# A change to a kernel

A Trainium2 kernel in raw Bass. Each change is traced through the code before it is run; then its result is given, and at the end why.

## The inputs

From the reference program:

~~~python
D_MODEL = 1024
BATCH = 1
SEQ = 512
DEPTH = 2
N_MIXERS = 2
N_A_LAYERS = (DEPTH + 1) // 2
N_B_LAYERS = DEPTH // 2
CONV_KERNEL = 31
POOL_WINDOWS = (2, 4, 8, 16)
N_POOL_GROUPS = len(POOL_WINDOWS)
POOL_GROUP_DIM = D_MODEL // N_POOL_GROUPS
D_FF = ((8 * D_MODEL // 3 + 127) // 128) * 128
FFN_CONV_KERNEL = 3
RMS_EPS = 1e-6
LN_EPS = 1e-5
kernel_name = "hybrid_conformerconv_msnpool_convffn"
_drawn_inputs = setup_inputs
def setup_inputs(seed: int = 0) -> dict:
    key = jax.random.key(seed)
    ks = jax.random.split(key, 24)
    f32 = jnp.float32
    D, G, Cg = D_MODEL, N_POOL_GROUPS, POOL_GROUP_DIM
    nrm = lambda k, shape, sc: jax.random.normal(k, shape, f32) * sc
    gain = lambda k, shape: 1.0 + 0.05 * jax.random.normal(k, shape, f32)
    return {
        "x": jax.random.normal(ks[0], (BATCH, SEQ, D), f32),
        "norm_mix": gain(ks[1], (DEPTH, D)),
        "norm_ffn": gain(ks[2], (DEPTH, D)),
        "conv_w_pw1": nrm(ks[3], (N_A_LAYERS, D, 2 * D), D ** -0.5),
        "conv_b_pw1": nrm(ks[4], (N_A_LAYERS, 2 * D), 0.02),
        "conv_w_dw": nrm(ks[5], (N_A_LAYERS, CONV_KERNEL, D), CONV_KERNEL ** -0.5),
        "conv_b_dw": nrm(ks[6], (N_A_LAYERS, D), 0.02),
        "conv_ln_g": gain(ks[7], (N_A_LAYERS, D)),
        "conv_ln_b": nrm(ks[8], (N_A_LAYERS, D), 0.02),
        "conv_w_pw2": nrm(ks[9], (N_A_LAYERS, D, D), D ** -0.5),
        "conv_b_pw2": nrm(ks[10], (N_A_LAYERS, D), 0.02),
        "pool_w": nrm(ks[11], (N_B_LAYERS, G, Cg, Cg), Cg ** -0.5),
        "pool_b": nrm(ks[12], (N_B_LAYERS, D), 0.02),
        "pool_scale": gain(ks[13], (N_B_LAYERS, D)),
        "ffn_w_up": nrm(ks[14], (DEPTH, D, 2 * D_FF), D ** -0.5),
        "ffn_w_dw": nrm(ks[15], (DEPTH, FFN_CONV_KERNEL, D_FF), FFN_CONV_KERNEL ** -0.5),
        "ffn_b_dw": nrm(ks[16], (DEPTH, D_FF), 0.02),
        "ffn_w_down": nrm(ks[17], (DEPTH, D_FF, D), D_FF ** -0.5),
        "final_norm": gain(ks[18], (D,)),
    }
def setup_inputs(seed=0):
    import zlib
    import numpy as np
    out = dict(_drawn_inputs(seed))
    spreads = {}
    factors = {'conv_b_pw1': 4.253,
     'conv_ln_b': 5.035,
     'conv_b_pw2': 3.193,
     'pool_b': 4.289,
     'ffn_b_dw': 4.644}
    for name, (base, spread) in spreads.items():
        noise = np.random.default_rng([zlib.crc32(name.encode()), seed]).standard_normal(out[name].shape)
        drawn = base * np.exp(spread * noise) if base else spread * noise
        out[name] = __import__('jax').numpy.asarray(drawn.astype(out[name].dtype))
    for name, factor in factors.items():
        out[name] = (out[name] * factor).astype(out[name].dtype)
    return out
~~~

## The kernel

This version passes the check below. Parts that the changes do not touch are left out, as marked.

~~~python
import concourse.bass as bass
from concourse import mybir
from contextlib import ExitStack
P = 128
D = 1024
T = 512
FF = 2816
KD = D // P
KF = FF // P
UNIT = 8 * 2 * P
PART = UNIT // 4
PARTS = 4
# ... lines 13 to 20 left out
HT = T // 2
# ... lines 22 to 25 left out
LN_EPS = 1e-5
DEPTH = 2
PW1_STEPS = 4
PW2_STEPS = 2
UP_STEPS = KF // 2
DOWN_STEPS = KD
PLAIN = 3
# ... lines 33 to 39 stand in the diff
PRODUCTS = len(ORDER)
PLACE = {product: n for n, product in enumerate(ORDER)}
RING = 4
TURNS = ((1, None), (5, None), (None, 0), (6, None), (None, 1), (3, None), (None, 2), (7, None), (None, 3),
         (2, None), (None, 4), (4, None), (None, 5), (None, 6), (None, 7))
MIXED = {5: 0, 6: 1, 7: 2, 4: 3}
M_PW1 = 0
# ... lines 47 to 52 left out
DRAINED_PW1, DRAINED_UP = 0, (PW1_STEPS, PW1_STEPS + PLAIN)
# ... lines 54 to 93 left out
def build(nc, x_in, vecs, ident_in, band_in, w_pw1, w_pw2, w_up, w_down, w_pool, out):
    f32, f32r = mybir.dt.float32, mybir.dt.float32r
    ALU, ACT = mybir.AluOpType, mybir.ActivationFunctionType
    MUL, ADD, SUB = ALU.mult, ALU.add, ALU.subtract
    ctx = ExitStack()
    with ctx:
# ... lines 100 to 124 left out
        u_hi = place("u_hi", [P, EARLY, T], f32r)
        U_LO = at[0]
        u_lo = place("u_lo", [P, KF, T], f32r)
        u_sum = place("u_sum", [P, KF, T], f32, U_LO)
        SIDE_AT = at[0]
# ... lines 130 to 135 left out
        w_raw = [place(f"w_raw{s}", [P, UNIT], f32) for s in range(2)]
# ... lines 137 to 156 left out
        as_is = [place(f"as_is{n}", [P, 2, 2, KH, HT], f32r, SIDE_AT + 32768 + 16384 * n) for n in range(2)]
        as_is_whole = [place(f"as_is_whole{n}", [P, 2, 2, KH, HT], f32, SIDE_AT + 32768 + 16384 * n) for n in range(2)]
# ... lines 159 to 199 left out
        bank = [ctx.enter_context(nc.psum_tensor(f"bank{b}", [P, T], f32)) for b in range(8)]
# ... lines 201 to 211 left out
        drained = sems("drained", 4)
# ... lines 213 to 235 left out
        u_rounded, u_split = sems("u_rounded"), sems("u_split")
# ... lines 237 to 241 left out
        corner_added, edge_added, gate_used = sem("corner_added"), sem("edge_added"), sems("gate_used")
        late_rounded, late_split = sem("late_rounded"), sem("late_split")
        h_scaled, mixed_added, mixed_rounded, mixed_split = sem("h_scaled"), sem("mixed_added"), sem("mixed_rounded"), sem("mixed_split")
        as_is_rounded, as_is_split = sem("as_is_rounded"), sem("as_is_split")
# ... lines 246 to 258 left out
        def as_f32(ap):
            return ap.bitcast(f32)
# ... lines 261 to 268 left out
        def raw_block(half, tile):
            return w_raw[0][:, half * UNIT_HALF:(half + 1) * UNIT_HALF].rearrange("p (k t c) -> p k t c", k=KH, t=2)[:, :, tile, :]
        def step_of(layer, i):
            return FAST * layer + i - PLAIN
        def job(layer, i, n):
            return step_of(layer, i) * PRODUCTS + n
        def u_high(k):
            return u_hi[:, k, :] if k < EARLY else late_hi[:, k - EARLY, :]
# ... lines 277 to 288 left out
        def _(sp):
            def load_x(n, first, last):
                sp.dma_start(x_res[:, first:last, :], x_in[:, first:last, :]).then_inc(x_loaded[n], 16)
# ... lines 292 to 304 left out
            def load_step(source, first, m, columns):
                for s in range(2):
                    sp.wait_ge(w_split[s], m)
                    sp.dma_start(w_raw[s][:, 0:columns], source[first + s]).then_inc(raw_loaded[s], 16)
# ... lines 309 to 315 left out
            load_step(w_pw2, 0, M_PW2, UNIT)
# ... lines 317 to 320 left out
            load_step(w_pw2, 2, M_PW2 + 1, UNIT)
            for layer in range(DEPTH):
                if layer == 1:
                    for t in range(2):
                        sp.wait_ge(gate_used[t], FAST)
                    sp.dma_start(band_raw[:, :], band_in).then_inc(band_loaded, 16)
                    load_step(w_pool, 0, M_POOL, POOL_UNIT)
                for i in range(PLAIN):
                    load_step(w_up, 2 * i + 2 * UP_STEPS * layer, M_UP[layer] + i, UNIT)
                for i in range(PLAIN, UP_STEPS):
                    before, source = step_of(layer, i), 2 * (i + UP_STEPS * layer)
# ... lines 332 to 340 left out
                    for u in range(2):
# ... lines 342 to 345 left out
                        sp.dma_start(w_raw[u][:, UNIT_HALF:UNIT], w_up[source + u][:, UNIT_HALF:UNIT]).then_inc(far_loaded[u], 16)
# ... lines 347 to 350 left out
                sp.dma_start(w_raw[1][:, 0:DOWN_UNIT], w_down[1 + 2 * DOWN_STEPS * layer]).then_inc(raw_loaded[1], 16)
                with sp.Fori(1, DOWN_STEPS) as e:
                    load_step(w_down, 2 * e + 2 * DOWN_STEPS * layer, M_DOWN[layer] + e, DOWN_UNIT)
            for h in range(2):
                for c in range(0, KD, 1 + h):
                    sp.wait_ge(out_ready, KD // 2 * h + c // 2 + 1)
                    sp.dma_start(out[:, c, h * HT:(h + 1) * HT], out_sb[:, c, h * HT:(h + 1) * HT]).then_inc(out_stored, 16)
# ... lines 358 to 367 stand in the diff
            nc.gpsimd.memset(ones[:, :], 1.0).then_inc(consts_set, 1)
            nc.gpsimd.memset(mean_w[:, :], NEAR_SCALE / D).then_inc(consts_set, 1)
            nc.gpsimd.memset(eps[:, 0:1], RMS_EPS).then_inc(consts_set, 1)
            nc.gpsimd.memset(eps[:, 1:2], LN_EPS).then_inc(consts_set, 1)
            nc.gpsimd.memset(act_in[:, :, 0:2], 0.0).then_inc(consts_set, 1)
            nc.gpsimd.memset(glu[:, :, 0:PAD], 0.0).then_inc(consts_set, 1)
# ... lines 374 to 384 left out
            def split(s, m):
                pool.wait_ge(w_rounded[s], m + 1)
                nc.gpsimd.tensor_tensor(w_lo[s][:, :], w_raw[s][:, :], as_f32(w_hi[s][:, :]), SUB).then_inc(w_split[s], 1)
            def split_even(n):
                pool.wait_ge(even_rounded, n + 1)
                nc.gpsimd.tensor_tensor(even_lo[:, n, :, :], by_phase(glu_even[:, n % 2, :]), as_f32(even_hi[:, n, :, :]), SUB).then_inc(even_split, 1)
            def build_lo(n):
                nc.gpsimd.tensor_tensor(block_lo[:, n * ENTRIES:(n + 1) * ENTRIES, :], quad_mask[:, :].unsqueeze(1).broadcast_to([P, ENTRIES, QUAD]),
                                        as_f32(tap_lo[:, n, :]).unsqueeze(2).broadcast_to([P, ENTRIES, QUAD]), MUL).then_inc(lo_built, 1)
# ... lines 394 to 400 left out
            nc.gpsimd.tensor_tensor(tap_lo[:, :, :], tap_pad[:, :, :, :].rearrange("p n i h -> p n (i h)"), as_f32(tap_hi[:, :, :]), SUB).then_inc(taps_split, 1)
# ... lines 402 to 431 left out
            for t in range(2):
                pool.wait_ge(side_added, 2 * (SIDE_TAPS - 2) + t + 1)
                nc.gpsimd.tensor_tensor(side_sum[t], side_sum[t], near_mean, SUB).then_inc(side_centred, 1)
            for c in range(3):
                nc.gpsimd.tensor_tensor(conv_out[:, c, :], conv_out[:, c, :], near_mean, SUB).then_inc(dev_early, 1)
# ... lines 437 to 445 left out
            split(1, M_PW2)
            add_parts(1)
            add_square(3)
            add_parts(2)
            pool.wait_ge(conv_added, 3)
            nc.gpsimd.tensor_tensor(dev_sq[:, 6, :], conv_out[:, 6, :], conv_out[:, 6, :], MUL).then_inc(sixth_squared, 1)
# ... lines 452 to 459 stand in the diff
            nc.gpsimd.tensor_tensor(up_lo[:, :], w_raw[0][:, :], as_f32(up_hi[:, :]), SUB).then_inc(w_split[0], 1)
            plain = band[:, 0:len(WINDOWS) * BAND].rearrange("p (g c) -> p g c", g=len(WINDOWS))
# ... lines 462 to 469 stand in the diff
        @block.scalar
        def _(act):
            def round_unit(s, m, columns):
                act.wait_ge(raw_loaded[s], 16 * (m + 1))
                act.wait_ge(unit_done[s], m)
                nc.scalar.activation(w_hi[s][:, 0:columns], w_raw[s][:, 0:columns], ACT.Copy).then_inc(w_rounded[s], 1)
            def round_x(c, norm, s_index, t, hi=h_hi):
                act.wait_ge(summed, s_index)
                nc.scalar.activation(sq[:, t, :], chunk(x_res, c), ACT.Square).then_inc(squared, 1)
                if norm is not None:
                    nc.scalar.activation(chunk(hi, c), chunk(x_res, c), ACT.Copy, scale=col(norm, c)).then_inc(h_rounded, 1)
# ... lines 481 to 484 left out
            nc.scalar.activation(warm[:, :], eps[:, 0:1], ACT.Copy)
# ... lines 486 to 488 left out
            def round_in(c):
                act.wait_ge(x_loaded[(0, 1, 2, 2, 3, 3, 4, 4)[c]], 16)
                nc.scalar.activation(h_hi[:, c, :], x_res[:, c, :], ACT.Copy, scale=col("mix0", c)).then_inc(h_rounded, 1)
            def round_part(n):
                act.wait_ge(part_loaded[n] if n < PARTS - 1 else raw_loaded[0], 16)
                at_part = slice(n * PART, (n + 1) * PART)
                nc.scalar.activation(w_hi[0][:, at_part], w_raw[0][:, at_part], ACT.Copy).then_inc(part_rounded if n < PARTS - 1 else w_rounded[0], 1)
# ... lines 496 to 504 left out
            nc.scalar.activation(w_hi[1][:, :], w_raw[1][:, :], ACT.Copy).then_inc(w_rounded[1], 1)
            for c in range(2, KD):
                square_in(c)
            round_unit(0, M_PW1 + 1, UNIT)
# ... lines 509 to 513 left out
            def read_spread(n, dst):
                act.wait_ge(spread_mm, n + 1)
                nc.scalar.activation(dst[:, :], bank[BANK_SUM][:, :], ACT.Copy).then_inc(spread_read, 1)
            def tap_columns():
                act.wait_ge(taps_loaded, 16)
                for n, c in enumerate(CONV_TILES):
                    for h in range(PARTS_OF_TAPS):
                        at, n_taps = COL["w_dw"] + c * TAPS + h * HALF_TAPS, min(HALF_TAPS, TAPS - h * HALF_TAPS)
                        nc.scalar.activation(tap_pad[:, n, 1:1 + n_taps, h], par[:, at:at + n_taps], ACT.Copy).then_inc(taps_copied, 1)
                act.wait_ge(ident_loaded, 16)
                for q in range(QUADS):
                    nc.scalar.activation(quad_mask[quad(q), :], ident[quad(q), quad(q)], ACT.Copy).then_inc(mask_set, 1)
                act.wait_ge(taps_copied, PARTS_OF_TAPS * len(CONV_TILES))
                act.wait_ge(mask_set, QUADS)
                nc.scalar.activation(tap_hi[:, :, :], tap_pad[:, :, :, :].rearrange("p n i h -> p n (i h)"), ACT.Copy).then_inc(taps_rounded, 1)
            def build_hi(first, last):
                for c in range(first, last):
                    block = nc.scalar.activation(block_hi[:, :, c], tap_pad[:, :, :, :].rearrange("p n i h -> p (n i h)"), ACT.Copy, scale=quad_mask[:, c:c + 1])
                if last == QUAD:
                    block.then_inc(hi_built, 1)
            def set_bias(q):
                source = par[quad(q), COL["b_dw"]:COL["b_dw"] + KD].rearrange("p (a b) -> p a b", a=2)[:, :, 2:4]
                for p in range(PHASES):
                    nc.scalar.activation(bias_out[quad(PARTS_OF_TAPS * p), q, :].rearrange("p (a b) -> p a b", a=2), source, ACT.Copy).then_inc(bias_set, 1)
            def sigmoid(i):
                for t in range(2):
                    act.wait_ge(drained[2 + t], DRAINED_PW1 + i + 1)
                    nc.scalar.activation(gate[:, t, :], gate[:, t, :], ACT.Sigmoid, bias=col("b_pw1", KD + 2 * i + t)).then_inc(gate_ready[t], 1)
            def round_even(n):
                act.wait_ge(glu_done[n % 2], CONV_TILES[n] // 2 + 1)
                nc.scalar.activation(even_hi[:, n, :, :], by_phase(glu_even[:, n % 2, :]), ACT.Copy).then_inc(even_rounded, 1)
# ... lines 545 to 558 left out
            round_unit(1, M_PW1 + 1, UNIT)
            sigmoid(0)
            build_hi(0, 8)
            round_unit(0, M_PW1 + 2, UNIT)
            build_hi(8, 24)
            sigmoid(1)
            round_unit(1, M_PW1 + 2, UNIT)
# ... lines 566 to 570 left out
            round_unit(0, M_PW1 + 3, UNIT)
            sigmoid(2)
            round_unit(1, M_PW1 + 3, UNIT)
            act.wait_ge(bias_set, QUADS * PHASES)
            drain_conv(0)
            for k in range(SIDE_TAPS):
                for t in range(2):
# ... lines 578 to 582 left out
                    nc.scalar.activation(side_product[t] if k else side_sum[t], glu[:, 2 + t, at_tap:at_tap + T], ACT.Copy, scale=col("w_dw", (4 + t) * TAPS + at_tap)).then_inc(side_ready, 1)
            round_unit(0, M_PW2, UNIT)
# ... lines 585 to 587 left out
            nc.scalar.activation(near_r[:, :], bank[BANK_MEAN][:, :], ACT.Copy).then_inc(near_copied, 1)
            round_unit(1, M_PW2, UNIT)
# ... lines 590 to 608 left out
            nc.scalar.activation(delta_tok[:, :], bank[BANK_DEV][:, 0:T:P], ACT.Copy, scale=1.0 / D).then_inc(delta_copied, 1)
# ... lines 610 to 613 left out
            def swish(c, tokens, n):
# ... lines 615 to 617 left out
                nc.scalar.activation(v_hi[:, c, tokens], conv_out[:, c, tokens], ACT.Copy).then_inc(v_rounded, 1)
            for half in range(2):
                swish(0, slice(half * HT, (half + 1) * HT), half + 1)
            for c in range(1, KD):
                swish(c, slice(0, T), c + 2)
            def pw2_step(j, next_m):
                for s in range(2):
# ... lines 625 to 628 left out
                    round_unit(s, next_m, UNIT)
# ... lines 630 to 634 left out
            def silu(layer, i, t):
                act.wait_ge(conv3_done[t], UP_STEPS * layer + i + 1)
                nc.scalar.activation(y[:, t, :], y[:, t, :], ACT.Silu).then_inc(silu_done[t], 1)
            def plain_step(layer, i):
                m, f = M_UP[layer], DRAINED_UP[layer]
                if 0 < i < PLAIN - 1:
                    round_unit(0, m + i + 1, UNIT)
# ... lines 642 to 670 stand in the diff
                slot_free(act, layer, i, n)
                if product in (1, 2, 4):
                    act.wait_ge((near_loaded if product == 1 else far_loaded)[0], 16 * step)
                    source = raw_block(0 if product == 1 else 1, 1 if product == 4 else 0)
                else:
                    act.wait_ge({5: sum1, 6: sum2, 7: sum3, 3: sum4}[product], step)
                    source = ring_sum[slot][:, :, :]
                nc.scalar.activation(ring_hi[slot][:, :, :], source, ACT.Copy).then_inc(op_rounded, 1)
            def round_gate(layer, i, half):
                step, at_half = step_of(layer, i), slice(half * UNIT_HALF, (half + 1) * UNIT_HALF)
                act.wait_ge((far_loaded if half else near_loaded)[1], 16 * (step + 1))
                if i == PLAIN:
                    act.wait_ge(unit_done[1], M_UP[layer] + PLAIN)
                else:
                    act.wait_ge(gate_done, 2 * step - 1 + half)
                nc.scalar.activation(w_hi[1][:, at_half], w_raw[1][:, at_half], ACT.Copy).then_inc(gate_rounded, 1)
            def copy_first(layer, i):
                act.wait_ge(product_done, job(layer, i, PLACE[1]) + 1)
                if step_of(layer, i):
                    act.wait_ge(edge_added, step_of(layer, i))
                nc.scalar.activation(first_two[:, 0:HT], bank[BANK_LOW][:, 0:HT], ACT.Copy).then_inc(first_copied, 1)
            def copy_fifth(layer, i):
                act.wait_ge(product_done, job(layer, i, PLACE[5]) + 1)
                if step_of(layer, i):
                    act.wait_ge(corner_added, step_of(layer, i))
                nc.scalar.activation(fifth, bank[BANK_EDGE][:, HT:T], ACT.Copy).then_inc(fifth_copied, 1)
            def copy_second(layer, i):
                act.wait_ge(product_done, job(layer, i, PLACE[6]) + 1)
                nc.scalar.activation(first_two[:, HT:T], bank[BANK_LOW][:, 0:HT], ACT.Copy).then_inc(second_copied, 1)
            def copy_low(layer, i):
                act.wait_ge(product_done, job(layer, i, PLACE[4]) + 1)
                act.wait_ge(conv3_done[1], UP_STEPS * layer + i)
# ... lines 703 to 709 stand in the diff
                if i > PLAIN:
                    silu(layer, i - 1, 1)
                    round_gate(layer, i, 1)
                copy_first(layer, i)
                copy_fifth(layer, i)
                round_op(layer, i, PLACE[7])
                round_op(layer, i, PLACE[2])
                copy_second(layer, i)
                round_op(layer, i, PLACE[4])
# ... lines 719 to 721 left out
                else:
                    round_op(layer, i + 1, PLACE[1])
                    round_op(layer, i + 1, PLACE[5])
                    round_gate(layer, i + 1, 0)
                    round_op(layer, i + 1, PLACE[6])
# ... lines 727 to 732 left out
                if last:
                    act.wait_ge(product_done, FAST * (layer + 1) * PRODUCTS)
                    round_unit(0, M_DOWN[layer], DOWN_UNIT)
# ... lines 736 to 739 left out
                if not last:
                    round_op(layer, i + 1, PLACE[3])
                else:
# ... lines 743 to 746 left out
                    round_unit(1, M_DOWN[layer], DOWN_UNIT)
                    for c in range(14, LATE):
                        round_late(layer, c)
            def round_band():
                act.wait_ge(band_loaded, 16)
                nc.scalar.activation(band[:, :], band_raw[:, :], ACT.Copy).then_inc(band_rounded, 1)
            def down_step(layer, j, columns):
                m = M_DOWN[layer]
                for t in range(2):
                    if columns[t] == POOL_UNIT:
                        round_band()
                    round_unit(0, m + 2 * j + t + 1, columns[t])
                    act.wait_ge(x_updated, X_DOWN[layer] + 2 * j + t + 1)
                    round_x(2 * j + t, "mix1" if layer == 0 else None, S_DOWN[layer] + 2 * j + t, t)
                    round_unit(1, m + 2 * j + t + 1, columns[t])
                    if layer == 1:
                        nc.scalar.activation(chunk(x_res, 2 * j + t), chunk(x_res, 2 * j + t), ACT.Copy, scale=col("final", 2 * j + t)).then_inc(final_scaled, 1)
            for layer in range(DEPTH):
                if layer == 1:
                    act.wait_ge(raw_loaded[0], 16 * (M_UP[1] + 1))
                    act.wait_ge(unit_done[1], M_POOL)
                    nc.scalar.activation(up_hi[:, :], w_raw[0][:, :], ACT.Copy).then_inc(w_rounded[0], 1)
# ... lines 769 to 772 left out
                    for group in range(len(WINDOWS)):
                        if group == 3:
                            plain = band[:, 0:len(WINDOWS) * BAND].rearrange("p (g c) -> p g c", g=len(WINDOWS))
                            nc.scalar.activation(band_first[:, :, START:2 * P], as_f32(plain[:, :, P + START:3 * P]), ACT.Copy).then_inc(first_rounded, 1)
                        for j in range(BLOCKS):
                            act.wait_ge(map_mm, BLOCKS * group + j // 2 * 2 + 2)
                            nc.scalar.activation(map_hi[:, j, group * GROUP:(group + 1) * GROUP], map_bank(group, j), ACT.Copy, scale=root_tok[:, j:j + 1]).then_inc(map_rounded, 1)
                    for c in range(KD):
                        act.wait_ge(x_updated, X_POOL + c + 1)
                        nc.scalar.activation(f_hi[:, c, :], x_res[:, c, :], ACT.Copy, scale=col("ffn1", c)).then_inc(h_rounded, 1)
                        nc.scalar.activation(pool_sq[:, c, :], x_res[:, c, :], ACT.Square).then_inc(squared, 1)
                        if c == 3:
                            round_unit(1, M_UP[1], UNIT)
                round_unit(0, M_UP[layer] + 1, UNIT)
# ... lines 787 to 802 left out
                else:
                    m = M_DOWN[1] + 2 * j + 1
                    round_unit(0, m, DOWN_UNIT)
# ... lines 806 to 808 left out
                    nc.scalar.activation(x_res[:, 2 * j, :], x_res[:, 2 * j, :], ACT.Copy, scale=col("final", 2 * j)).then_inc(final_scaled, 1)
            act.wait_ge(summed, S_DOWN[1] + KD - 1)
            for h in range(2):
                act.wait_ge(half_updated, h + 1)
                nc.scalar.activation(sq[:, 1, h * HT:(h + 1) * HT], x_res[:, KD - 1, h * HT:(h + 1) * HT], ACT.Square).then_inc(half_squared, 1)
                nc.scalar.activation(x_res[:, KD - 1, h * HT:(h + 1) * HT], x_res[:, KD - 1, h * HT:(h + 1) * HT], ACT.Copy, scale=col("final", KD - 1)).then_inc(final_scaled, 1)
# ... lines 815 to 820 left out
        def _(dve):
            V = nc.vector
            def split_unit(s, m, columns):
                dve.wait_ge(w_rounded[s], m + 1)
                V.tensor_tensor(w_lo[s][:, 0:columns], w_raw[s][:, 0:columns], as_f32(w_hi[s][:, 0:columns]), SUB).then_inc(w_split[s], 1)
            def clear_sums():
                V.memset(sumsq[:, :], 0.0).then_inc(summed, 1)
            def split_x(c, norm, h_index, q_index, s_index, t, hi=h_hi, lo=h_lo):
                if norm is not None:
                    dve.wait_ge(h_rounded, h_index + 1)
                    V.scalar_tensor_tensor(chunk(lo, c), chunk(x_res, c), col(norm, c), as_f32(chunk(hi, c)), MUL, SUB).then_inc(h_split, 1)
# ... lines 832 to 840 left out
            def split_in(c):
                dve.wait_ge(x_loaded[(0, 1, 2, 2, 3, 3, 4, 4)[c]], 16)
                dve.wait_ge(h_rounded, H_IN + c + 1)
                V.scalar_tensor_tensor(h_lo[:, c, :], x_res[:, c, :], col("mix0", c), as_f32(h_hi[:, c, :]), MUL, SUB).then_inc(h_split, 1)
            def split_part(n):
# ... lines 846 to 850 left out
                V.tensor_tensor(w_lo[0][:, at_part], w_raw[0][:, at_part], as_f32(w_hi[0][:, at_part]), SUB).then_inc(part_split if n < PARTS - 1 else w_split[0], 1)
# ... lines 852 to 880 left out
            V.tensor_tensor(pool_shift[:, :], col("pool_b", 0, KD), col("pool_s", 0, KD), MUL).then_inc(pool_vecs, 1)
            for group, w in enumerate(WINDOWS):
                V.tensor_scalar(pool_gain[:, 2 * group:2 * group + 2], col("pool_s", 2 * group, 2), 1.0 / w, None, MUL).then_inc(pool_vecs, 1)
            def taps(n, first=0, last=TAPS):
                for k in range(first, last):
                    for t in range(2):
                        c, acc = 2 * SUM_PAIRS[n] + t, bank[BANKS_ACC[t]][:, :]
                        src, w = glu[:, 2 * n + t, k:k + T], col("w_dw", c * TAPS + k)
                        if k:
                            dve.wait_ge(tap_step[t], TAPS * n + k + (n == 1 and k >= CENTRED_AT))
                            V.scalar_tensor_tensor(acc if k < TAPS - 1 - n * SIDE_TAPS else conv_out[:, c, :], src, w, acc, MUL, ADD).then_inc(tap_step[t], 1)
                        else:
# ... lines 893 to 895 left out
                            V.tensor_scalar(acc, src, w, col("b_dw", c), MUL, ADD).then_inc(tap_step[t], 1)
# ... lines 897 to 902 left out
            def drain_gate(i):
                for t in range(2):
                    dve.wait_ge(unit_done[0], M_PW1 + i + 1)
                    V.tensor_tensor(gate[:, t, :], bank[BANKS_PW1[i][0] + t][:, :], rms[:, :], MUL).then_inc(drained[2 + t], 1)
            def scale_val(i):
                for t in range(2):
                    val = bank[BANKS_PW1[i][1] + t][:, :]
                    dve.wait_ge(unit_done[1], M_PW1 + i + 1)
                    V.tensor_tensor(val, val, rms[:, :], MUL).then_inc(drained[t], 1)
            def multiply(i):
                for t in range(2):
                    dve.wait_ge(gate_ready[t], i + 1)
                    dve.wait_ge(drained[t], DRAINED_PW1 + i + 1)
# ... lines 916 to 919 left out
                    V.scalar_tensor_tensor(dst, bank[BANKS_PW1[i][1] + t][:, :], col("b_pw1", 2 * i + t), gate[:, t, :], ADD, MUL).then_inc(glu_done[t], 1)
# ... lines 921 to 950 left out
            V.scalar_tensor_tensor(var_bank, var_tok[:, :], -1.0, var_bank, MUL, ADD).then_inc(var_step, 1)
# ... lines 952 to 955 left out
            def centre(c):
                V.tensor_tensor(conv_out[:, c, :], conv_out[:, c, :], bank[BANK_DELTA][:, :], SUB).then_inc(centred, 1)
# ... lines 958 to 963 left out
            V.tensor_tensor(conv_out[:, 0, 0:HT], conv_out[:, 0, 0:HT], bank[BANK_HALF][:, 0:HT], MUL).then_inc(normed, 1)
            centre(1)
            dve.wait_ge(spread_mm, 1)
            V.tensor_tensor(conv_out[:, 0, HT:T], conv_out[:, 0, HT:T], bank[BANK_SUM][:, HT:T], MUL).then_inc(normed, 1)
            for c in range(1, KD):
                dve.wait_ge(centred, c + 1)
                V.tensor_tensor(conv_out[:, c, :], conv_out[:, c, :], bank[BANK_SUM][:, :], MUL).then_inc(normed, 1)
# ... lines 971 to 973 left out
            for j in range(PW2_STEPS):
                for s in range(2):
# ... lines 976 to 982 left out
                    split_unit(s, M_PW2 + j + 1, UNIT)
            def conv_rest(layer, i, t):
                w, done = COL["ffn_dw"] + 4 * (layer * KF + 2 * i + t), UP_STEPS * layer + i + 1
                dve.wait_ge(tap2_done[t], done)
                V.scalar_tensor_tensor(y[:, t, :], act_in[:, t, 1:1 + T], par[:, w + 1:w + 2], y[:, t, :], MUL, ADD).then_inc(tap1_done[t], 1)
                dve.wait_ge(tap1_done[t], done)
                V.scalar_tensor_tensor(y[:, t, :], act_in[:, t, 0:T], par[:, w:w + 1], y[:, t, :], MUL, ADD).then_inc(conv3_done[t], 1)
            def plain_step(layer, i):
                m = M_UP[layer]
                for t in range(2):
                    dve.wait_ge(unit_done[0], m + i + 1)
# ... lines 994 to 1038 stand in the diff
                n = MIXED[product]
                dve.wait_ge(mixed_rounded, 4 * layer + n + 1)
                dve.wait_ge(mixed_added, 4 * (layer + 1))
                V.tensor_tensor(mixed[n][:, 1, :, :], mixed_whole[n][:, :, :], as_f32(mixed[n][:, 0, :, :]), SUB).then_inc(mixed_split, 1)
            def add_weights(layer, i, product):
                n, step = PLACE[product], step_of(layer, i)
                slot_free(dve, layer, i, n)
                dst, one, two = [ring_sum[job(layer, i, m) % RING][:, :, :] for m in (n, PLACE[5], PLACE[6])]
                if product == 5:
                    dve.wait_ge(near_loaded[0], 16 * (step + 1))
                    dve.wait_ge(far_loaded[0], 16 * (step + 1))
                    V.tensor_tensor(dst, raw_block(0, 1), raw_block(1, 1), ADD).then_inc(sum1, 1)
                if product == 6:
                    dve.wait_ge(sum1, step + 1)
                    V.tensor_tensor(dst, one, raw_block(0, 0), SUB).then_inc(sum2, 1)
                if product == 3:
                    dve.wait_ge(sum2, step + 1)
                    V.tensor_tensor(dst, raw_block(1, 0), two, SUB).then_inc(sum4, 1)
                if product == 7:
                    V.tensor_tensor(dst, raw_block(0, 0), raw_block(0, 1), SUB).then_inc(sum3, 1)
            def split_op(layer, i, product):
                n = PLACE[product]
                slot, step = job(layer, i, n) % RING, step_of(layer, i)
                dve.wait_ge(op_rounded, job(layer, i, n) + 1)
                if product == 5:
                    dve.wait_ge(sum2, step + 1)
                if product == 6:
                    dve.wait_ge(sum4, step + 1)
                source = {1: raw_block(0, 0), 2: raw_block(1, 0), 4: raw_block(1, 1)}.get(product, ring_sum[slot][:, :, :])
                V.tensor_tensor(ring_lo[slot][:, :, :], source, as_f32(ring_hi[slot][:, :, :]), SUB).then_inc(op_split, 1)
            def split_gate(layer, i, half):
# ... lines 1070 to 1083 stand in the diff
                V.tensor_tensor(u_sum[:, 2 * i + t, :], gate_bank(i, t)[:, :], y[:, t, :], MUL).then_inc(gate_used[t], 1)
            def fast_step(layer, i):
                last, after = i == UP_STEPS - 1, step_of(layer, i) + 1
                if i > PLAIN:
                    use_gate(layer, i - 1, 0)
                    split_gate(layer, i, 1)
                    use_gate(layer, i - 1, 1)
                add_weights(layer, i, 7)
                split_op(layer, i, 7)
                split_op(layer, i, 2)
                split_op(layer, i, 4)
                dve.wait_ge(product_done, job(layer, i, PLACE[7]) + 1)
                dve.wait_ge(fifth_copied, after)
                if not last:
                    split_op(layer, i + 1, 1)
                V.tensor_tensor(act_in[:, 1, 2 + HT:2 + T], bank[BANK_LOW][:, 0:HT], fifth, ADD).then_inc(corner_added, 1)
                if not last:
                    add_weights(layer, i + 1, 5)
# ... lines 1102 to 1104 left out
                if not last:
                    add_weights(layer, i + 1, 6)
                    split_op(layer, i + 1, 5)
                    split_gate(layer, i + 1, 0)
# ... lines 1109 to 1111 left out
                else:
                    add_weights(layer, i + 1, 3)
                    split_op(layer, i + 1, 6)
                conv_rest(layer, i, 1)
                if not last:
                    split_op(layer, i + 1, 3)
# ... lines 1118 to 1137 left out
            for layer in range(DEPTH):
                if layer == 1:
# ... lines 1140 to 1143 left out
                    def split_maps(group):
                        for j in range(BLOCKS):
                            dve.wait_ge(map_rounded, BLOCKS * group + j // 2 * 2 + 2)
                            at_group = slice(group * GROUP, (group + 1) * GROUP)
                            V.scalar_tensor_tensor(map_lo[:, j, at_group], map_bank(group, j), root_tok[:, j:j + 1], as_f32(map_hi[:, j, at_group]), MUL, SUB).then_inc(map_split, 1)
                    def split_updated(c):
                        dve.wait_ge(h_rounded, H_POOL + c + 1)
                        V.scalar_tensor_tensor(f_lo[:, c, :], x_res[:, c, :], col("ffn1", c), as_f32(f_hi[:, c, :]), MUL, SUB).then_inc(h_split, 1)
                    def update(c):
# ... lines 1153 to 1157 left out
                        V.scalar_tensor_tensor(start_sum[:, 0:w - 1], src[:, 0:w - 1], float(w), inv_count[:, 0:w - 1], MUL, MUL).then_inc(start_scaled, 1)
                        dve.wait_ge(start_scaled, c + 1)
                        V.scalar_tensor_tensor(x_res[:, c, 0:w - 1], start_sum[:, 0:w - 1], gain, x_res[:, c, 0:w - 1], MUL, ADD).then_inc(start_added, 1)
                        dve.wait_ge(start_added, c + 1)
                        V.scalar_tensor_tensor(x_res[:, c, w - 1:T], src[:, w - 1:T], gain, x_res[:, c, w - 1:T], MUL, ADD).then_inc(x_updated, 1)
# ... lines 1163 to 1174 left out
                    split_unit(1, M_UP[1], UNIT)
# ... lines 1176 to 1190 left out
                for t in range(2):
                    dve.wait_ge(gate_used[t], FAST * (layer + 1))
# ... lines 1193 to 1197 left out
            for h in range(2):
# ... lines 1199 to 1205 left out
                for c in range(0, KD, 2):
                    V.tensor_tensor(out_sb[:, c:c + 2, at_half], x_res[:, c:c + 2, at_half], bank[BANKS_LAST[h][2]][:, at_half].unsqueeze(1).broadcast_to([P, 2, HT]), MUL).then_inc(out_ready, 1)
        @block.tensor
        def _(pe):
            M = nc.tensor
# ... lines 1211 to 1224 left out
            def wait_drained(banks, count):
                for b in banks:
                    pe.wait_ge(drained[b], count)
# ... lines 1228 to 1230 left out
            def h_chunks(first, at_once):
                def before(k):
                    if k == 0 or k >= at_once:
                        pe.wait_ge(h_split, first + max(k + 1, at_once))
# ... lines 1235 to 1380 left out
            def first_pw2():
                for s in range(2):
                    pe.wait_ge(w_split[s], M_PW2 + 1)
                for half in range(2):
                    at_half = slice(half * HT, (half + 1) * HT)
                    pe.wait_ge(v_rounded, half + 1)
# ... lines 1387 to 1416 left out
            def plain_step(layer, i):
                h = h_chunks(H_PW2, 6) if layer == 0 else h_chunks(H_POOL, 2)
                for s in range(2):
                    wait_drained((2 * s, 2 * s + 1), DRAINED_UP[layer] + i)
# ... lines 1421 to 1424 left out
            def product(layer, i, which):
                step, n = step_of(layer, i), PLACE[which]
                slot = job(layer, i, n) % RING
                if i == PLAIN:
                    if which in MIXED:
                        pe.wait_ge(mixed_split, 4 * layer + MIXED[which] + 1)
                    else:
                        pe.wait_ge(as_is_split, 2 * layer + (1 if which == 1 else 2))
# ... lines 1433 to 1445 left out
                half = slice(HT, T) if which in (5, 3) else slice(0, HT)
                dst = bank[BANK_LOW if which in (1, 6, 7, 4) else BANK_EDGE][:, half]
                if which in MIXED:
                    hi, lo = [mixed[MIXED[which]][:, part, :, :] for part in range(2)]
                else:
                    at, tokens = {1: (0, 0), 2: (1, 0), 3: (1, 1)}[which]
                    hi, lo = [as_is[at][:, tokens, part, :, :] for part in range(2)]
                for k in range(KH):
# ... lines 1454 to 1456 left out
                    last = M.matmul(dst, b, hi[:, k, :], start=False, stop=which in (2, 3, 4) and k == KH - 1, skip_group_check=True)
                last.then_inc(product_done, 1)
            def gate_chunk(layer, i, k):
                step = step_of(layer, i)
                if k == 0:
                    if i == PLAIN:
                        pe.wait_ge(as_is_split, 2 * (layer + 1))
                    if i == PLAIN + 1:
                        wait_drained((2, 3), DRAINED_UP[layer] + PLAIN)
                    if step > 1:
                        for t in range(2):
                            pe.wait_ge(gate_used[t], step - 1)
                if k % KH == 0:
                    pe.wait_ge(gate_split, 2 * step + k // KH + 1)
                hi, lo = [as_is[k // KH][:, :, part, k % KH, :] for part in range(2)]
# ... lines 1472 to 1477 left out
                if k % KH == KH - 1:
# ... lines 1479 to 1492 left out
            def last_half(h):
# ... lines 1494 to 1496 left out
                for s in range(2):
                    pe.wait_ge(w_split[s], M_DOWN[1] + KD)
                    for k in range(DOWN_K):
                        kk = s * DOWN_K + k
                        last = three_passes(dst, s, k * P, u_high(kk)[:, at_half], u_lo[:, kk, at_half], kk == 0, kk == KF - 1)
# ... lines 1502 to 1508 left out
                last.then_inc(half_mm, 1)
            def down_step(layer, j, tiles=2):
                for t in range(tiles):
                    e = 2 * j + t
                    pe.wait_ge(drained[t], DRAINED_UP[layer] + PLAIN)
                    pe.wait_ge(x_updated, X_DOWN[layer] + e - 1)
# ... lines 1515 to 1521 stand in the diff
                                pe.wait_ge(late_split, LATE * layer + LATE_GROUPS[kk])
                            last = three_passes(bank[t][:, :], s, k * P, u_high(kk), u_lo[:, kk, :], kk == 0, kk == KF - 1)
                        last.then_inc(unit_done[s], 1)
            for layer in range(DEPTH):
                if layer == 1:
                    for group in range(len(WINDOWS)):
# ... lines 1528 to 1534 left out
                        for j in range(BLOCKS):
                            for k in range(2):
# ... lines 1537 to 1539 left out
                                first = M.matmul(map_bank(group, j), tok_hi, hi, start=k == 0, stop=False)
                                if group == 2 and j == 0 and k == 0:
                                    first.then_inc(unit_done[0], 1)
# ... lines 1543 to 1569 left out
                for i in range(PLAIN, UP_STEPS):
                    for which, k in TURNS:
                        if which is None:
                            gate_chunk(layer, i, k)
                        else:
                            product(layer, i, which)
# ... lines 1576 to 1582 left out
            for t in range(2):
                pe.wait_ge(gate_used[t], 2 * FAST)
# ... lines 1585 to 1598 left out
def kernel(**inputs):
# ... lines 1600 to 1610 left out
    pw1 = a["conv_w_pw1"][0].reshape(KD, P, 2, PW1_STEPS, 2 * P).transpose(3, 2, 1, 0, 4).reshape(2 * PW1_STEPS, P, UNIT)
    pw2 = a["conv_w_pw2"][0].reshape(KD, P, 2 * PW2_STEPS, 2 * P).transpose(2, 1, 0, 3).reshape(2 * PW2_STEPS, P, UNIT)
    up = a["ffn_w_up"].reshape(DEPTH, KD, P, 2, UP_STEPS, 2 * P).transpose(0, 4, 3, 2, 1, 5).reshape(DEPTH * 2 * UP_STEPS, P, UNIT)
# ... lines 1614 to 1629 left out
~~~

## The check

Each version is built for the chip and then run in the instruction-level simulator with its race detector on. The run must end, and the outputs must be finite and agree with the reference within bounds. A version can fail by a data race, a semaphore race, a deadlock, NaN or inf, wrong values, a read of memory that it has not written, or a refusal by the build. The simulator fills memory that was never written with NaN and refuses most reads of bytes that still belong to an earlier tile.

## Change 1, to the kernel above

~~~diff
--- before.py
+++ after.py
@@ -33,7 +33,7 @@
 FAST = UP_STEPS - PLAIN
 UNIT_HALF = UNIT // 2
 KH = KD // 2
-EARLY = 2 * PLAIN
+EARLY = 6
 LATE = KF - EARLY
 LATE_GROUPS = {6: 4, 10: 8, 14: 12, 18: 14, 20: 16}
 ORDER = (1, 5, 6, 3, 7, 2, 4)
@@ -358,10 +358,6 @@
             sp.wait_ge(out_stored, 16 * 2 * KD)
         @block.gpsimd
         def _(pool):
-            def split_as_is(layer, n):
-                pool.wait_ge(as_is_rounded, 2 * layer + n + 1)
-                pool.wait_ge(mixed_added, 4 * (layer + 1))
-                nc.gpsimd.tensor_tensor(as_is[n][:, :, 1, :, :], as_is_whole[n][:, :, 1, :, :], as_f32(as_is[n][:, :, 0, :, :]), SUB).then_inc(as_is_split, 1)
             def split_late(layer, c):
                 pool.wait_ge(late_rounded, LATE * layer + c + 1)
                 nc.gpsimd.tensor_tensor(u_lo[:, EARLY + c, :], u_sum[:, EARLY + c, :], as_f32(late_hi[:, c, :]), SUB).then_inc(late_split, 1)
@@ -452,8 +448,6 @@
             for c in range(KD):
                 pool.wait_ge(v_rounded, c + 2)
                 nc.gpsimd.tensor_tensor(v_lo[:, c, :], conv_out[:, c, :], as_f32(v_hi[:, c, :]), SUB).then_inc(v_split, 1)
-            for n in range(2):
-                split_as_is(0, n)
             for c in range(LATE):
                 split_late(0, c)
             pool.wait_ge(w_rounded[0], M_UP[1] + 1)
@@ -462,8 +456,6 @@
             starts = band[:, len(WINDOWS) * BAND:BAND_COLS].rearrange("p (g c) -> p g c", g=len(WINDOWS))
             pool.wait_ge(band_rounded, 1)
             nc.gpsimd.tensor_tensor(band_first[:, :, 0:START], as_f32(plain[:, :, P:P + START]), as_f32(starts), ADD).then_inc(first_rounded, 1)
-            for n in range(2):
-                split_as_is(1, n)
             for c in range(LATE):
                 split_late(1, c)
         CONSTS = 10 + 2 * PHASES + max(WINDOWS) - 1
@@ -642,29 +634,37 @@
                 for t in range(2):
                     act.wait_ge(drained[t], f + i + 1)
                     conv_middle(layer, i, t)
+                if i == PLAIN - 1:
+                    round_op(layer, PLAIN, 0)
                 for t in range(2):
                     silu(layer, i, t)
                 if i == 1:
-                    for product in (5, 6, 7, 4):
-                        round_mixed(layer, product)
-                    for n in range(2):
-                        round_as_is(layer, n)
+                    round_as_is(layer, 1)
+                    round_mixed(layer, 5)
+                    round_mixed(layer, 6)
                 if i == PLAIN - 1:
-                    for n in range(4):
+                    for n in range(1, 4):
                         round_op(layer, PLAIN, n)
                     round_gate(layer, PLAIN, 0)
+                else:
+                    round_unit(1, m + i + 1, UNIT)
+                if i < EARLY // 2:
+                    for t in range(2):
+                        act.wait_ge(drained[2 + t], f + i + 1)
+                        nc.scalar.activation(u_hi[:, 2 * i + t, :], y[:, t, :], ACT.Copy).then_inc(u_rounded[t], 1)
+                if i == 0:
+                    round_as_is(layer, 0)
+                if i == 1:
+                    round_mixed(layer, 7)
+                    round_mixed(layer, 4)
+                if i == PLAIN - 1:
                     round_gate(layer, PLAIN, 1)
-                for t in range(2):
-                    act.wait_ge(drained[2 + t], f + i + 1)
-                    nc.scalar.activation(u_hi[:, 2 * i + t, :], y[:, t, :], ACT.Copy).then_inc(u_rounded[t], 1)
-                if i < PLAIN - 1:
-                    round_unit(1, m + i + 1, UNIT)
             def round_mixed(layer, product):
                 n = MIXED[product]
                 act.wait_ge(mixed_added, 4 * layer + n + 1)
                 nc.scalar.activation(mixed[n][:, 0, :, :], mixed_whole[n][:, :, :], ACT.Copy).then_inc(mixed_rounded, 1)
             def round_as_is(layer, n):
-                act.wait_ge(h_scaled, KD * (layer + 1))
+                act.wait_ge(h_scaled, KD * layer + KH * (n + 1))
                 nc.scalar.activation(as_is[n][:, :, 0, :, :], as_is_whole[n][:, :, 1, :, :], ACT.Copy).then_inc(as_is_rounded, 1)
             def round_op(layer, i, n):
                 product, slot, step = ORDER[n], job(layer, i, n) % RING, step_of(layer, i) + 1
@@ -703,7 +703,10 @@
                 nc.scalar.activation(act_in[:, 1, 2:2 + HT], bank[BANK_LOW][:, 0:HT], ACT.Copy).then_inc(low_copied, 1)
             def round_late(layer, c):
                 act.wait_ge(product_done, job(layer, UP_STEPS - 1, PLACE[(5, 6, 7, 4)[c // 4]]) + 1)
-                act.wait_ge(gate_used[c % 2], step_of(layer, (EARLY + c) // 2) + 1)
+                if EARLY + c < 2 * PLAIN:
+                    act.wait_ge(drained[2 + c % 2], DRAINED_UP[layer] + PLAIN)
+                else:
+                    act.wait_ge(gate_used[c % 2], step_of(layer, (EARLY + c) // 2) + 1)
                 nc.scalar.activation(late_hi[:, c, :], u_sum[:, EARLY + c, :], ACT.Copy).then_inc(late_rounded, 1)
             def fast_step(layer, i):
                 last, after = i == UP_STEPS - 1, step_of(layer, i) + 1
@@ -994,45 +997,68 @@
                     V.tensor_tensor(act_in[:, t, 2:2 + T], bank[t][:, :], rms[:, :], MUL).then_inc(drained[t], 1)
                 if 0 < i < PLAIN - 1:
                     split_unit(0, m + i + 1, UNIT)
+                if i == PLAIN - 1:
+                    add_weights(layer, PLAIN, 5)
                 for t in range(2):
                     conv_rest(layer, i, t)
-                if i == 0:
-                    scale_h(layer)
-                if i == 1:
-                    for product in (5, 6, 7, 4):
-                        add_mixed(layer, product)
                 if i == PLAIN - 1:
-                    build_ahead(layer)
+                    split_op(layer, PLAIN, 1)
+                before_gate(layer, i)
                 for t in range(2):
                     dve.wait_ge(silu_done[t], UP_STEPS * layer + i + 1)
                     V.tensor_tensor(y[:, t, :], y[:, t, :], rms[:, :], MUL).then_inc(act_scaled[t], 1)
-                if i == 1:
-                    for product in (5, 6):
-                        split_mixed(layer, product)
-                if i == PLAIN - 1:
-                    for half in range(2):
-                        split_gate(layer, PLAIN, half)
                 for t in range(2):
                     dve.wait_ge(act_scaled[t], PLAIN * layer + i + 1)
                     dve.wait_ge(unit_done[1], m + i + 1)
-                    V.tensor_tensor(y[:, t, :], bank[2 + t][:, :], y[:, t, :], MUL).then_inc(drained[2 + t], 1)
-                for t in range(2):
-                    dve.wait_ge(u_rounded[t], PLAIN * layer + i + 1)
-                    V.tensor_tensor(u_lo[:, 2 * i + t, :], y[:, t, :], as_f32(u_hi[:, 2 * i + t, :]), SUB).then_inc(u_split[t], 1)
+                    V.tensor_tensor(y[:, t, :] if i < EARLY // 2 else u_sum[:, 2 * i + t, :], bank[2 + t][:, :], y[:, t, :], MUL).then_inc(drained[2 + t], 1)
                 if i < PLAIN - 1:
                     split_unit(1, m + i + 1, UNIT)
+                else:
+                    split_gate(layer, PLAIN, 0)
+                for t in range(2 if i < EARLY // 2 else 0):
+                    dve.wait_ge(u_rounded[t], EARLY // 2 * layer + i + 1)
+                    V.tensor_tensor(u_lo[:, 2 * i + t, :], y[:, t, :], as_f32(u_hi[:, 2 * i + t, :]), SUB).then_inc(u_split[t], 1)
+                behind_gate(layer, i)
+            def before_gate(layer, i):
+                if i == 0:
+                    scale_h(layer, 0, 2)
                 if i == 1:
-                    for product in (7, 4):
-                        split_mixed(layer, product)
-            def scale_h(layer):
+                    add_mixed(layer, 5)
+                    add_mixed(layer, 6)
+                if i == PLAIN - 1:
+                    add_weights(layer, PLAIN, 6)
+                    split_op(layer, PLAIN, 5)
+                    split_mixed(layer, 5)
+            def behind_gate(layer, i):
+                if i == 0:
+                    scale_h(layer, 2, KD)
+                if i == 1:
+                    add_mixed(layer, 7)
+                    add_mixed(layer, 4)
+                    split_as_is(layer, 0)
+                    split_as_is(layer, 1)
+                if i == PLAIN - 1:
+                    split_op(layer, PLAIN, 6)
+                    split_mixed(layer, 6)
+                    add_weights(layer, PLAIN, 3)
+                    split_op(layer, PLAIN, 3)
+                    split_gate(layer, PLAIN, 1)
+                    split_mixed(layer, 7)
+                    split_mixed(layer, 4)
+            def scale_h(layer, first, last):
                 norm = "ffn0" if layer == 0 else "ffn1"
-                for c in range(KD):
+                for c in range(first, last):
                     V.scalar_tensor_tensor(as_is_whole[c // KH][:, :, 1, c % KH, :], x_res[:, c, :].rearrange("p (h t) -> p h t", h=2), col(norm, c), rms[:, :].rearrange("p (h t) -> p h t", h=2), MUL, MUL).then_inc(h_scaled, 1)
+            def split_as_is(layer, n):
+                dve.wait_ge(as_is_rounded, 2 * layer + n + 1)
+                dve.wait_ge(mixed_added, 4 * (layer + 1))
+                V.tensor_tensor(as_is[n][:, :, 1, :, :], as_is_whole[n][:, :, 1, :, :], as_f32(as_is[n][:, :, 0, :, :]), SUB).then_inc(as_is_split, 1)
             def add_mixed(layer, product):
                 near, far = [[whole[:, half, 1, :, :] for half in range(2)] for whole in as_is_whole]
                 whole = [part[:, :, :] for part in mixed_whole]
                 dve.wait_ge(h_scaled, KD * (layer + 1))
-                dve.wait_ge(mixed_added, 4 * layer + MIXED[product]) if layer or MIXED[product] else None
+                if layer or MIXED[product]:
+                    dve.wait_ge(mixed_added, 4 * layer + MIXED[product])
                 a, b = {5: (near[1], near[0]), 6: (far[1], whole[0]), 7: (far[1], near[1]), 4: (far[0], whole[1])}[product]
                 V.tensor_tensor(whole[MIXED[product]], a, b, SUB).then_inc(mixed_added, 1)
             def split_mixed(layer, product):
@@ -1070,14 +1096,6 @@
                 at_half = slice(half * UNIT_HALF, (half + 1) * UNIT_HALF)
                 dve.wait_ge(gate_rounded, 2 * step_of(layer, i) + half + 1)
                 V.tensor_tensor(w_lo[1][:, at_half], w_raw[1][:, at_half], as_f32(w_hi[1][:, at_half]), SUB).then_inc(gate_split, 1)
-            def build_ahead(layer):
-                split_op(layer, PLAIN, 1)
-                add_weights(layer, PLAIN, 5)
-                add_weights(layer, PLAIN, 6)
-                split_op(layer, PLAIN, 5)
-                add_weights(layer, PLAIN, 3)
-                split_op(layer, PLAIN, 6)
-                split_op(layer, PLAIN, 3)
             def use_gate(layer, i, t):
                 dve.wait_ge(silu_done[t], UP_STEPS * layer + i + 1)
                 dve.wait_ge(gate_done, 2 * (step_of(layer, i) + 1))
@@ -1515,7 +1533,7 @@
                     for s in range(2):
                         pe.wait_ge(w_split[s], M_DOWN[layer] + e + 1)
                         for b in range(2):
-                            pe.wait_ge(u_split[b], PLAIN * (layer + 1))
+                            pe.wait_ge(u_split[b], EARLY // 2 * (layer + 1))
                         for k in range(DOWN_K):
                             kk = s * DOWN_K + k
                             if kk in LATE_GROUPS:
~~~

### Trace

1. The diff, hunk by hunk.
- `EARLY = 6`: feeds `u_hi`, `late_hi`, `LATE`, `round_late`.
- GpSimd: `split_as_is` and its two call loops go (`as_is`, `as_is_split`).
- ScalarE `plain_step`: reorders `round_op`, `round_as_is`, `round_mixed`, `round_gate`, `round_unit(1, ...)` and the `u_hi` rounding; `round_as_is` gets a new `h_scaled` count.
- `round_late`: a branch for `EARLY + c < 2 * PLAIN`.
- VectorE `plain_step`: new order through `before_gate` and `behind_gate`; `scale_h` in two pieces; `split_as_is` now here; `u_sum` or `y` as gate destination; `u_split` counts by `EARLY // 2`.
- `build_ahead` goes (`sum1`, `sum2`, `sum4`, `op_split`).
- TensorE `down_step`: `u_split` count by `EARLY // 2`.

2. The constants. `PLAIN = 3`, so `2 * PLAIN` was 6 and `EARLY = 6` changes nothing; `LATE = 16`, `EARLY // 2 = 3`. `if i < EARLY // 2` is true for i = 0, 1, 2, so the product still goes to `y` and `u_rounded` and `u_split` still count 3 per layer. In `round_late`, `6 + c < 6` is never true. TensorE's wait stays `3 * (layer + 1)`. These edits are inert and add no space.

3. `h_scaled` and `as_is`. Could ScalarE read unscaled chunks? VectorE issues chunks 0 and 1 before the gate at i = 0, and 2 to 7 behind it. `round_as_is(0, 0)` waits for 0 + 4 = 4 and reads only `as_is_whole[0]`, chunks 0 to 3; `round_as_is(0, 1)` waits for 8. Layer 1 waits for 12 and 16. All increments come from VectorE's strict FIFO. Before chunk 2, VectorE waits for `u_rounded` of i = 0, which ScalarE raises before `round_as_is(layer, 0)`. No cycle at i = 0.

4. `split_as_is` on VectorE. It overwrites part 1 of `as_is`, which `add_mixed` reads. It waits `mixed_added, 4 * (layer + 1)`, and all four `add_mixed` calls stand before it (5 and 6 before the gate at i = 1, then 7 and 4 behind it). `as_is_rounded` reaches `2 * layer + 1` at ScalarE's i = 0 and `2 * layer + 2` at its i = 1, after `silu`. So the in-place write is ordered after both readers. The operands are SBUF tiles, with starts on the same partitions, and `as_is_split` has one incrementing engine. TensorE's waits of `2 * layer + 1` and `+ 2` keep their meaning.

5. Mixed operands at i = 1. ScalarE's `round_mixed` 5 and 6 wait for `mixed_added` `4 * layer + 1` and `+ 2`; VectorE adds both before it waits for `silu_done`. For 7 and 4, ScalarE has already issued the `u_hi` rounding that VectorE's `u_rounded` wait needs, so VectorE reaches those adds. `split_unit(1, m + 2)` on VectorE needs `round_unit(1, m + 2)`, which now precedes ScalarE's wait for `drained[2 + t]`; its `unit_done[1]` count comes from TensorE's step i = 1. This closes.

6. i = 2 in layer 0, step `step_of(0, 3)` = 8 * 0 + 3 - 3 = 0. VectorE's order is now: `add_weights` 5 (`sum1` to 1), `conv_rest`, `split_op` 1, `add_weights` 6 (`sum2` to 1), `split_op` 5, `split_mixed` 5, the `rms` product, the gate product (`drained[2 + t]`), `split_gate(0, 3, 0)`, `u_lo`, then `behind_gate`. ScalarE's order is `conv_middle`, `round_op` n = 0, `silu`, `round_op` n = 1, 2, 3, `round_gate` half 0, `u_hi`, `round_gate` half 1.

7. Can `round_op` n = 0 stall before `silu`? It is product 1 and waits `near_loaded[0]` at 16. The lines issuing the near load are left out. `split_op` 1 on VectorE waits `op_rounded` 1, which `round_op` n = 0 gives. With `ORDER = (1, 5, 6, 3, 7, 2, 4)`, n = 1 is product 5 and waits `sum1` at 1: given. n = 2 is product 6 and waits `sum2` at 1: given in `before_gate`. `split_op` 5 then waits `op_rounded` 2 and `sum2` 1: both come.

8. n = 3 is product 3. The line is `act.wait_ge({5: sum1, 6: sum2, 7: sum3, 3: sum4}[product], step)`, with step = 0 + 1 = 1. The only increment of `sum4` is in `add_weights`: `V.tensor_tensor(dst, raw_block(1, 0), two, SUB).then_inc(sum4, 1)`, under `if product == 3`. For i = PLAIN that call now stands in `behind_gate`, after `split_op(layer, PLAIN, 6)` and `split_mixed(layer, 6)`, so behind `split_gate(layer, PLAIN, 0)` too. The old `build_ahead` made it before the gate product.

9. Can VectorE reach it? `split_gate` waits `dve.wait_ge(gate_rounded, 2 * step_of(layer, i) + half + 1)`, that is 1. `gate_rounded` is raised only by `round_gate`, and ScalarE issues `round_gate(layer, PLAIN, 0)` after the loop `for n in range(1, 4)`. ScalarE stands at n = 3 for `sum4` >= 1; VectorE stands at `split_gate` for `gate_rounded` >= 1. Each increment lies behind the other's wait. The Trainium skill's page on PSUM states that ScalarE and VectorE queues are strict FIFO, so neither later instruction passes the blocked one. In layer 0 both semaphores start without any earlier increment: the fast steps that also raise them lie after `plain_step`. The cycle has no exit.

10. A second cycle stands even without that one. `split_op` has `if product == 6: dve.wait_ge(sum4, step + 1)`, here `sum4` >= 1. In `behind_gate`, `split_op(layer, PLAIN, 6)` comes before `add_weights(layer, PLAIN, 3)` on the same VectorE queue. VectorE would wait for its own later instruction. `fast_step` keeps the opposite order: `add_weights(layer, i + 1, 3)`, then `split_op(layer, i + 1, 6)`.

11. Remaining places. `split_gate` half 1 and `split_mixed` 7 and 4 are never reached. The early `as_is[0]` high-part write by ScalarE is ordered through `h_scaled`, behind VectorE's `unit_done[0]` wait; other names on that memory stand in left-out lines. No printed line shows a race or a refused operand earlier than i = 2.

12. Weighing. Both cycles are certain on every schedule, since they follow from program order on in-order queues. The first met is ScalarE at `sum4` against VectorE at `gate_rounded`, in layer 0, plain step 2; the second, `split_op` 6 ahead of `add_weights` 3, would stop VectorE alone. TensorE then never gets `gate_split`, and the run should not end. The forecast is a deadlock.

Verdict before the run: it deadlocks (chance of passing: 2 in 100).

### Result

The version deadlocked.

~~~text
DeadlockException: Deadlock detected!
simulate(): machine quiescent with 33 timeline(s) still parked — deadlock:
  core 0 I-1038: parked on SemWait { wait: SyncWait { sync_type: semaphore, id: 208, ant_name: Some("sum4"), wait_mode: sem_ge_imm, wait_value: Some(1), wait_reg: None }, receive_overhead_ns: 8 }
  core 0 I-244: parked on SemWait { wait: SyncWait { sync_type: semaphore, id: 207, ant_name: Some("sum3"), wait_mode: sem_ge_imm, wait_value: Some(1), wait_reg: None }, receive_overhead_ns: 0 }
  core 0 I-2845: parked on SemWait { wait: SyncWait { sync_type: semaphore, id: 212, ant_name: Some("gate_rounded"), wait_mode: sem_ge_imm, wait_value: Some(1), wait_reg: None }, receive_overhead_ns: 7 }
  core 0 I-605: parked on SemWait { wait: SyncWait { sync_type: semaphore, id: 223, ant_name: Some("late_rounded"), wait_mode: sem_ge_imm, wait_value: Some(1), wait_reg: None }, receive_overhead_ns: 35 }
[cut]
~~~

## Trying a fix

Steps 8 and 9 found it: I-1038's `sum4` >= 1 is ScalarE's `round_op` n = 3; I-2845's `gate_rounded` >= 1 is VectorE's `split_gate`. The cut message hides step 10's cycle. Moving `add_weights(layer, PLAIN, 3)` into `before_gate` opens both.

~~~diff
--- before.py
+++ after.py
@@ -1029,4 +1029,5 @@
                     add_weights(layer, PLAIN, 6)
                     split_op(layer, PLAIN, 5)
+                    add_weights(layer, PLAIN, 3)
                     split_mixed(layer, 5)
             def behind_gate(layer, i):
@@ -1041,5 +1042,4 @@
                     split_op(layer, PLAIN, 6)
                     split_mixed(layer, 6)
-                    add_weights(layer, PLAIN, 3)
                     split_op(layer, PLAIN, 3)
                     split_gate(layer, PLAIN, 1)
~~~

`sum4` now rises before the gate product, so `round_op` n = 3 passes and `round_gate` half 0 can raise `gate_rounded`. `split_op` 6 finds `sum4` at 1, and the sum reads product 6's slot before that split, as in `build_ahead`. Counts and space stay unchanged in both layers. The left-out `slot_free`, load waits and overlays around `as_is` could still hide a second deadlock or race, since the run never passed plain step 2; passing is likelier. Chance of passing: 83 in 100.

The patched version passed the check.

The run confirms that both waits are now met in both layers, and the race detector found no race behind them; it was not run on a chip. The patch cures the fault and gives up only the placing of one sum behind the gate product. "The cut message hides step 10's cycle" is false: VectorE parked at `split_gate`, ahead of `split_op(layer, PLAIN, 6)`, so that cycle was not reached. The forecast's doubts about `slot_free`, the load waits and the overlays were guesses at left-out lines.

## Why change 1 failed

The rule, from the Trainium skill's page on PSUM, is that ScalarE and VectorE queues are strict FIFO; the cycle itself follows from the code. Before the change, `build_ahead` raised `sum4` ahead of both `split_gate` calls and ahead of `split_op(layer, PLAIN, 6)`.

A chip would hang too, since neither of these two queues can pass its wait; the skill's page on debugging hangs names an unsatisfiable set of waits as a usual cause. Not run on a chip.

The trace in hindsight. The forecast was right. Steps 8 and 9 decided it, and they hold. The second fault in step 10 is real in the code, but no run shows it alone; the patched version does not have it, because the moved call now comes first. Step 7 rested on the near load, whose lines are left out; the pass shows that this wait is met. The pass also agrees with the steps that found `as_is`, the mixed operands and `EARLY` sound, for this simulator only.

To carry over. When instructions of two in-order engines are regrouped around a step, list for each moved call which semaphore it raises and which waits of its own engine now stand ahead of it. Check that none of those waits needs an increment that the other engine makes only behind its own wait for the moved call. The other engine's wait may stand ahead of that increment, as it does in the patched version, when the moved call comes before the first engine's wait. Check also that no engine waits for an increment that only its own later call makes.
